# A change to a kernel

A Trainium2 kernel in raw Bass for eight cores. Each change is traced through the code before it is run; then its result is given, and at the end why.

## The inputs

From the reference program:

~~~python
D_MODEL = 2048
BATCH = 1
SEQ = 128
DEPTH = 1
DEC_BATCH = 1
DEC_SEQ = 512
PAST_LEN = 128
GRID_W = 64
D_A = 1024
H_B = 32
HEAD_DIM = 64
D_B = H_B * HEAD_DIM
LORA_W = 96
LORA_A = 96
LORA_G = 256
N_DIR = 2
PEER_HEADS = 8
N_KEYS = 128
N_EXPERTS = N_KEYS * N_KEYS
D_KEY = 256
HALF_KEY = D_KEY // 2
PEER_TOPK = 16
TOKEN_BLOCK = 128
RMS_EPS = 1e-6
GN_EPS = 64e-5
IN_WIDTHS = (D_A, D_A, D_A, D_B, D_B, D_B, LORA_W, LORA_W, LORA_A, LORA_A, LORA_G, D_MODEL, D_MODEL)
D_IN = 3 * D_A + 3 * D_B + 2 * LORA_W + 2 * LORA_A + LORA_G + 2 * D_MODEL
kernel_name = "hybrid_conv_rwkv7_peer_prefix_dit"
_drawn_inputs = setup_inputs
def setup_inputs(seed: int = 0) -> dict:
    key = jax.random.key(seed)
    ks = iter(jax.random.split(key, 32))
    nrm = lambda shape, s: jax.random.normal(next(ks), shape, jnp.float32) * s
    L = DEPTH
    return {
        "x_prompt": nrm((BATCH, SEQ, D_MODEL), 1.0),
        "x_sample": nrm((DEC_BATCH, DEC_SEQ, D_MODEL), 1.0),
        "state_rwkv": nrm((DEC_BATCH, L, N_DIR, H_B, HEAD_DIM, HEAD_DIM), 0.5),
        "c": nrm((DEC_BATCH, D_MODEL), 1.0),
        "c_ctx": nrm((D_MODEL,), 1.0),
        "w_ada": nrm((L, D_MODEL, 6 * D_MODEL), 0.5 * D_MODEL ** -0.5),
        "b_ada": nrm((L, 6 * D_MODEL), 0.01),
        "norm1_g": 1.0 + nrm((L, D_MODEL), 0.1),
        "norm2_g": 1.0 + nrm((L, D_MODEL), 0.1),
        "w_in": nrm((L, D_MODEL, D_IN), D_MODEL ** -0.5),
        "conv_w": nrm((L, 3, D_A), 0.5),
        "w_out_a": nrm((L, D_A, D_MODEL), D_A ** -0.5),
        "w0": nrm((L, N_DIR, D_B), 1.0),
        "w_up": nrm((L, N_DIR, LORA_W, D_B), 0.5 * LORA_W ** -0.5),
        "a0": nrm((L, N_DIR, D_B), 0.1),
        "a_up": nrm((L, N_DIR, LORA_A, D_B), 0.5 * LORA_A ** -0.5),
        "g_up": nrm((L, LORA_G, D_B), LORA_G ** -0.5),
        "k_k": 0.85 + nrm((L, D_B), 0.05),
        "k_a": 1.0 + nrm((L, D_B), 0.05),
        "r_k": nrm((L, H_B, HEAD_DIM), 0.1),
        "ln_g": 1.0 + nrm((L, D_B), 0.1),
        "ln_b": nrm((L, D_B), 0.01),
        "w_o": nrm((L, D_B, D_MODEL), D_B ** -0.5),
        "w_mix": nrm((L, D_MODEL, D_MODEL), D_MODEL ** -0.5),
        "w_q": nrm((L, D_MODEL, PEER_HEADS * D_KEY), D_MODEL ** -0.5),
        "sub_keys": nrm((L, 2, PEER_HEADS, N_KEYS, HALF_KEY), HALF_KEY ** -0.5),
        "u_tab": nrm((L, N_EXPERTS, D_MODEL), D_MODEL ** -0.5),
        "v_tab": nrm((L, N_EXPERTS, D_MODEL), 0.5),
        "final_g": 1.0 + nrm((D_MODEL,), 0.1),
    }
def setup_inputs(seed=0):
    import zlib
    import numpy as np
    out = dict(_drawn_inputs(seed))
    spreads = {}
    factors = {'state_rwkv': 8.0, 'b_ada': 2.871, 'k_k': 26.677, 'ln_g': 4.888, 'ln_b': 47.477}
    for name, (base, spread) in spreads.items():
        noise = np.random.default_rng([zlib.crc32(name.encode()), seed]).standard_normal(out[name].shape)
        drawn = base * np.exp(spread * noise) if base else spread * noise
        out[name] = __import__('jax').numpy.asarray(drawn.astype(out[name].dtype))
    for name, factor in factors.items():
        out[name] = (out[name] * factor).astype(out[name].dtype)
    return out
~~~

## The kernel

This version passes the check below. Parts that the changes do not touch are left out, as marked.

~~~python
from contextlib import ExitStack
import numpy as np
import concourse.bass as bass
from concourse import mybir
F32 = mybir.dt.float32
F32R = mybir.dt.float32r
U32 = mybir.dt.uint32
ALU = mybir.AluOpType
ACT = mybir.ActivationFunctionType
AX = mybir.AxisListType
P = 128
N_CORES = 8
D = 2048
KT = D // P
# ... lines 15 to 23 left out
PEER_HEADS = 8
N_KEYS = 128
TOPK = 16
UK = 8
MOD_EARLY, MOD_PE = 2 * KT, 12
WIDE = P
# ... lines 30 to 33 left out
NO = OWN_S + OWN_P
# ... lines 35 to 54 left out
def halves(ap):
    return ap.rearrange("p (a n) -> p a n", a=2)
# ... lines 57 to 63 left out
        self.hi_done = nc.alloc_semaphore(name + "_hi_done")
        self.lo_done = nc.alloc_semaphore(name + "_lo_done")
        self.used = nc.alloc_semaphore(name + "_used")
    def load(self, sync, r, slot):
        if r:
            sync.wait_ge(self.lo_done, 2 * r + slot - 1)
        sync.dma_start(self.raw[:, slot, :], self.dram[2 * self.order[r] + slot]).then_inc(self.loaded[slot], 16)
# ... lines 71 to 97 left out
    CHUNK, PARTS, PART_SLOTS, ROW_SLOTS, W_SLOTS = 512, 4, 3, 3, 2
# ... lines 99 to 111 left out
        sb = lambda name, *shape, dt=F32: ctx.enter_context(nc.sbuf_tensor("fr_" + name, [P, *shape], dt))
        sem = lambda name: nc.alloc_semaphore("fr_" + name)
        ada, prod, sq = scratch
        rows = sb("rows", ROW_SLOTS, D)
        cond, sig, padded, ident, ones = sb("cond", KT, 2), sb("sig", KT, 2), sb("padded", KT, P), sb("ident", P), sb("ones", P)
# ... lines 117 to 127 left out
        small_loaded, sig_done, zeroed, cond_done = (sem(n) for n in ("small", "sig", "zeroed", "cond_done"))
# ... lines 129 to 133 left out
        part_done, copied, turned, tile_done = (sem(n) for n in ("part_done", "copied", "turned", "tile"))
        gain_done, amp_done, shift_done = (sem(n) for n in ("gain_done", "amp", "shift"))
        chunk_added = sem("chunk_added")
        affine, hi_done, lo_done, used = (sem(n) for n in ("affine", "hi", "lo", "used"))
# ... lines 138 to 140 left out
        block = ctx.enter_context(nc.Block())
# ... lines 142 to 296 left out
        def _(pool):
            def split_weights(u):
                pool.wait_ge(w_hi_done, u + 1)
                if u >= W_SLOTS:
                    pool.wait_ge(used, 2 * (u - W_SLOTS + 1))
                pool.tensor_tensor(packed(w_lo, u), raw_of(u), packed(w_hi, u).bitcast(F32), ALU.subtract
                                   ).then_inc(w_lo_done, 1)
            for u in range(N_W):
                split_weights(u)
# ... lines 306 to 388 left out
    bank, first, end = kind[-1]
# ... lines 390 to 394 left out
def project(nc, io, name, dram, tiles, x_hi, x_lo, order, late=None, mi=None):
    with ExitStack() as ctx:
        sem = lambda n: nc.alloc_semaphore(name + n)
        ws = WeightStream(nc, ctx, name + "_w", dram, order)
# ... lines 399 to 411 left out
        block = ctx.enter_context(nc.Block())
# ... lines 413 to 426 left out
            def _(pool):
                mi.load_constants(pool, io)
                for s in range(2):
                    pool.wait_ge(stored[s], 16 * 3 * PAIRS // 2)
                mi.load_first_group(pool, io)
                pool.wait_ge(mi.group_loaded, 16 * 5 * PAIRS)
        @block.tensor
        def _(pe):
            for r in range(N):
                if r >= 2:
                    pe.wait_ge(copied, r - 1)
                for slot in range(2):
                    ws.products(pe, r, slot, ps[:, r % 2], x_hi, x_lo, tiles[r][1])
# ... lines 440 to 517 left out
        sb = lambda name, *shape: ctx.enter_context(nc.sbuf_tensor("r_" + name, [P, *shape], F32))
        self.masks, self.causal = sb("masks", LEVELS_DONE + 1, TOK), sb("causal", 2, TOK)
        self.ident, self.eye64 = sb("ident", P), sb("eye64", TOK)
# ... lines 521 to 526 left out
        self.const_loaded, self.low_done, self.made = (nc.alloc_semaphore("mi_" + n) for n in ("const", "low", "made"))
        self.group_loaded = nc.alloc_semaphore("mi_group")
    def load_constants(self, pool, io):
        half = lambda f: slice(f * TOK, (f + 1) * TOK)
        const = lambda dst, src: pool.dma_start(dst, src).then_inc(self.const_loaded, 16)
        const(self.kv[:, 0], io["dirs"])
        const(self.low[:].rearrange("p k d t -> p (k d) t"), io["lora"].rearrange("n p t -> p n t"))
        for dst, src in ((self.ident, "ident"), (self.head_ones, "r_head_ones"), (self.par, "r_par"), (self.ends, "ends"),
                         (self.stays, "stays")):
# ... lines 536 to 555 left out
        for part in (self.sel_own[0:TOK], self.sel_c[TOK:P, 0], self.sel_c[0:TOK, 1]):
# ... lines 557 to 568 left out
        def sb(name, *shape, dt=F32):
            return ctx.enter_context(nc.sbuf_tensor("r_" + name, [P, *shape], dt))
        sem = lambda name: nc.alloc_semaphore("r_" + name)
        masks, causal, ident, eye64, lm, head_ones, par = mi.masks, mi.causal, mi.ident, mi.eye64, mi.lm, mi.head_ones, mi.par
# ... lines 573 to 579 left out
        tok = sb("tok", NS, 5, W)
# ... lines 581 to 591 left out
        bank = ctx.enter_context(nc.psum_tensor("r_bank", [P, 6, 512], F32))
# ... lines 593 to 608 left out
        block = ctx.enter_context(nc.Block())
        after = lambda names, i, name: len(names) * i + names.index(name) + 1
# ... lines 611 to 615 left out
        half = lambda f: slice(f * TOK, (f + 1) * TOK)
        cols = lambda c: slice(c * TOK, (c + 1) * TOK)
# ... lines 618 to 622 left out
        both = lambda t: t.rearrange("p (a n) -> p a n", a=2)
# ... lines 624 to 1260 left out
        def _(pool):
            pool.wait_ge(ready, READY)
            for k in range(2):
                prepare_pool(pool, k, 0)
            for i in range(N_GROUPS):
                inverse_pool(pool, i, lambda k: prepare_pool(pool, k, i + 1) if i + 1 < N_GROUPS else None)
# ... lines 1267 to 1304 left out
def finish_rwkv(nc, io, gd, y):
    PIECES = ((0, 6), (6, 12), (12, 16))
    with ExitStack() as ctx:
        sb = lambda s, *shape: ctx.enter_context(nc.sbuf_tensor("f_" + s, [P, *shape], F32))
        sem = lambda s: nc.alloc_semaphore("f_" + s)
        own = sb("own", N_GROUPS, PAIRS, 2, NO)
        head_mean, gain, shift, g_up = sb("head_mean", P), sb("gain", NJ), sb("shift", NJ), sb("g_up", 2, D)
# ... lines 1312 to 1314 left out
        loaded, summed, centred, squared, square_sums, rooted, gate_done, step, log_done = (
            sem(n) for n in ("loaded", "summed", "centred", "squared", "square_sums", "rooted", "gate", "step", "log"))
        block = ctx.enter_context(nc.Block())
# ... lines 1318 to 1322 left out
        def _(sync):
            sync.dma_start(own[:], io["own_out"].rearrange("g p a s t -> p g a s t")).then_inc(loaded, 16)
            for dst, src in ((head_mean, "head_mean"), (gain, "ln_g"), (shift, "ln_b"), (g_up, "g_up"), (eps, "eps")):
                sync.dma_start(dst[:], io[src]).then_inc(loaded, 16)
        @block.gpsimd
        def _(pool):
            pool.memset(y[:, :, NO:], 0.0)
# ... lines 1330 to 1370 left out
class WeightRing:
    SLOTS = 4
    def __init__(self, nc, ctx, dram):
# ... lines 1374 to 1376 left out
        self.used = nc.alloc_semaphore("own_w_used")
        self.first = self.end = self.issued = 0
    def stage(self, count):
        self.first, self.end = self.end, self.end + count
        return self
    def load(self, sync):
        for u in range(self.issued, min(self.end + self.SLOTS, self.count)):
            if u >= self.SLOTS:
                sync.wait_ge(self.used, u - self.SLOTS + 1)
            sync.dma_start(self.raw[:, u % self.SLOTS, :], self.dram[u]).then_inc(self.loaded[u % self.SLOTS], 16)
            self.issued = u + 1
    def wait_used(self, eng, n):
        eng.wait_ge(self.used, self.first + n)
    def product(self, pe, r, out, x, n, first=0, tiles=KT):
        u = self.first + r
        pe.wait_ge(self.loaded[u % self.SLOTS], 16 * (u // self.SLOTS + 1))
        for k in range(tiles):
            w = self.raw[:, u % self.SLOTS, (first + k) * P:(first + k + 1) * P]
            last = pe.matmul(out, w, x[:, k, 0:n], start=(k == 0), stop=(k == tiles - 1))
        return last
def norm_own(nc, io, name, x, n, groups, gain, scale, shift, out, x_dram=None, out_dram=None, stored=None, ws=None):
    QUARTERS, KQ = 4, KT // 4
    with ExitStack() as ctx:
        sb = lambda s, *shape: ctx.enter_context(nc.sbuf_tensor(name + s, [P, *shape], F32))
        sem = lambda s: nc.alloc_semaphore(name + s)
# ... lines 1402 to 1405 left out
        amp_done, rooted, rstd_done, step = sem("amp_done"), sem("rooted"), sem("rstd_done"), sem("step")
        block = ctx.enter_context(nc.Block())
        STEPS = 1 + (2 * len(groups) if scale is not None else 1)
# ... lines 1409 to 1433 left out
        def _(pe):
            pe.wait_ge(loaded, 48)
            for q in range(QUARTERS):
                pe.wait_ge(squared, q + 1)
                for k in range(KQ):
                    last = pe.matmul(ps[:, 0:n], ones[:], sq[:, q % 2, k, :], start=(q == 0 and k == 0),
                                     stop=(q == QUARTERS - 1 and k == KQ - 1))
                last.then_inc(summed, 1)
# ... lines 1442 to 1468 left out
def conv_own(nc, io, ws, h, z_out):
    with ExitStack() as ctx:
        sb = lambda s, *shape: ctx.enter_context(nc.sbuf_tensor("a_" + s, [P, *shape], F32))
        sem = lambda s: nc.alloc_semaphore("a_" + s)
# ... lines 1473 to 1478 left out
        block = ctx.enter_context(nc.Block())
# ... lines 1480 to 1491 left out
        STEPS = 8
        @block.gpsimd
        def _(pool):
            pool.memset(z_out[:, :, NO:], 0.0)
        @block.sync
        def _(sync):
            sync.dma_start(taps[:], io["conv_w"]).then_inc(consts_loaded, 16)
            sync.dma_start(edges[:], io["edges"]).then_inc(consts_loaded, 16)
            ws.load(sync)
        @block.tensor
        def _(pe):
            for j in range(ZT):
                for s in range(3):
                    if j >= 2:
                        pe.wait_ge(*((c_copied, j - 1), (z_done, 2 * (j - 1)), (conv_done, STEPS * (j - 1)))[s])
                    n = WIDE if s == 2 else max(width(j), WIDE)
                    ws.product(pe, 3 * j + s, ps[:, j % 2, s, 0:n], h, n).then_inc(ws.used, 1)
        @block.scalar
        def _(act):
            for j in range(ZT):
                ws.wait_used(act, 3 * j + 1)
                if j >= 2:
                    act.wait_ge(z_done, 2 * (j - 1))
                act.activation(c[:, j % 2, 0:width(j)], ps[:, j % 2, 0, 0:width(j)], ACT.Copy).then_inc(c_copied, 1)
# ... lines 1516 to 1536 left out
def gates_own(nc, io, ws, h, z, gated_a, gate_b, gd):
    UNITS = 5
    with ExitStack() as ctx:
        sem = lambda s: nc.alloc_semaphore("g_" + s)
        ws.stage(UNITS * KT // 2 + 2)
        sig = ctx.enter_context(nc.sbuf_tensor("g_sig", [P, 2, NO], F32))
        ps = ctx.enter_context(nc.psum_tensor("g_ps", [P, 2, 3, 512], F32))
        sig_done, gated = sem("sig"), sem("gated")
        block = ctx.enter_context(nc.Block())
        @block.sync
        def _(sync):
            ws.load(sync)
        @block.tensor
        def _(pe):
            for i in range(KT // 2):
# ... lines 1552 to 1556 left out
                for s in range(2):
                    if i:
                        pe.wait_ge(sig_done, 4 * (i - 1) + 2 * (s + 1))
                    for e in (1, 2):
                        ws.product(pe, UNITS * i + 2 * s + e, ps[:, s, e, 0:WIDE], h, WIDE).then_inc(ws.used, 1)
            pe.wait_ge(sig_done, 2 * KT)
            for e in range(2):
                ws.product(pe, UNITS * KT // 2 + e, ps[:, e, 1, 0:WIDE], h, WIDE).then_inc(ws.used, 1)
# ... lines 1565 to 1577 left out
        def _(dve):
            for n in range(KT):
                s = n % 2
                dve.wait_ge(sig_done, 2 * n + 1)
                dve.tensor_tensor(gated_a[:, n, :], sig[:, s, :], ps[:, s, 0, 0:NO], ALU.mult).then_inc(gated, 1)
def merge_own(nc, io, ws, y, gated_a, gate_b, merged):
    with ExitStack() as ctx:
        sem = lambda s: nc.alloc_semaphore("mg_" + s)
# ... lines 1586 to 1588 left out
        block = ctx.enter_context(nc.Block())
        @block.gpsimd
        def _(pool):
            pool.memset(merged[:, :, NO:], 0.0)
        @block.sync
        def _(sync):
            ws.load(sync)
        @block.tensor
        def _(pe):
            for n in range(KT):
                if n >= 2:
                    pe.wait_ge(gated, n - 1)
                ws.product(pe, n, ps[:, n % 2, 0:WIDE], y, WIDE).then_inc(ws.used, 1)
        @block.vector
        def _(dve):
            for n in range(KT):
                ws.wait_used(dve, n + 1)
                dve.tensor_tensor(merged[:, n, 0:NO], gate_b[:, n, :], ps[:, n % 2, 0:NO], ALU.mult).then_inc(gated, 1)
                dve.wait_ge(gated, n + 1)
                dve.tensor_tensor(merged[:, n, 0:NO], merged[:, n, 0:NO], gated_a[:, n, :], ALU.add).then_inc(summed, 1)
def mix_own(nc, io, ws, merged, gate1, x1):
    with ExitStack() as ctx:
        sem = lambda s: nc.alloc_semaphore("mx_" + s)
# ... lines 1612 to 1614 left out
        block = ctx.enter_context(nc.Block())
        @block.sync
        def _(sync):
            sync.dma_start(x1, io["x_ext"][:, :, 0:NO]).then_inc(x_loaded, 16)
            ws.load(sync)
        @block.tensor
        def _(pe):
            for n in range(KT):
                if n >= 2:
                    pe.wait_ge(added, 2 * (n - 1))
                ws.product(pe, n, ps[:, n % 2, 0:WIDE], merged, WIDE).then_inc(ws.used, 1)
        @block.vector
        def _(dve):
            dve.wait_ge(x_loaded, 16)
            for n in range(KT):
                ws.wait_used(dve, n + 1)
# ... lines 1631 to 1801 stand in the diff
            sem(n) for n in ("spread", "scored", "gelu", "zeroed", "weighed", "out_done", "out_copied", "out_turned", "added"))
# ... lines 1803 to 1817 stand in the diff
                                        ).then_inc(u_loaded[s], 16)
                if t >= SLOTS:
                    pool.wait_ge(out_done, t - SLOTS + 1)
                pool.indirect_dma_start(v[:, s, :], None, io["v_tab"], bass.IndirectOffsetOnAxis(ids[:, t:t + 1], 0)
# ... lines 1822 to 1835 stand in the diff
                    if t == 0:
# ... lines 1837 to 1842 stand in the diff
                        pe.matmul(place, pick_one[:, t % 2, :], h_hi[:, col], start=True, stop=False)
                        last = pe.matmul(place, pick_one[:, t % 2, :], h_lo[:, col], start=False, stop=True)
                    last.then_inc(spread, 1)
# ... lines 1846 to 1866 stand in the diff
                    last = pe.transpose(turned_back(a, b)[:, (k - a) * NO:(k - a + 1) * NO], out_rows[:, k * P:(k + 1) * P],
                                        ident[0:NO, 0:NO])
# ... lines 1869 to 1912 stand in the diff
                    if half or t:
# ... lines 1914 to 1924 stand in the diff
                    dve.tensor_tensor(out[:, a:b, t0:t1], turned_back(a, b).rearrange("p (k t) -> p k t", t=NO)[:, :, t0:t1],
                                      gate2[:, a:b, col:col + 1].to_broadcast((P, b - a, t1 - t0)), ALU.mult).then_inc(added, 1)
            dve.wait_ge(added, 2 * len(PIECES))
            dve.tensor_tensor(x1, x1, out[:], ALU.add).then_inc(added, 1)
def phase(build_phase, nc, *args, **kwargs):
    with nc.cleanup_on_exit():
        build_phase(nc, *args, **kwargs)
def program(nc, io):
    y_stored, state_stored = nc.alloc_semaphore("y_stored"), nc.alloc_semaphore("state_stored")
    with ExitStack() as outer:
        keep = lambda n, *shape: outer.enter_context(nc.sbuf_tensor(n, [P, *shape], F32))
        mod = keep("mod", 6 * KT, 2)
        tiles = lambda q: mod[:, q * KT:(q + 1) * KT, :]
        shift1, scale1, gate1, shift2, scale2, gate2 = (tiles(q) for q in range(6))
        with ExitStack() as mixer:
            with ExitStack() as shared:
                scratch = [shared.enter_context(nc.sbuf_tensor("fr_" + n, [P, *shape], F32))
# ... lines 1942 to 1945 left out
            h_hi = ctx.enter_context(nc.sbuf_tensor("h_hi", [P, KT, NT], F32R))
            with nc.sbuf_tensor("x_in", [P, KT, NT], F32) as x:
                pass
            h_lo = ctx.enter_context(nc.sbuf_tensor("h_lo", [P, KT, NT], F32R))
# ... lines 1950 to 1953 left out
            phase(project, nc, io, "kvr", io["w_kvr"], [kvr[n] for n in order], h_hi, h_lo, order, late=(mod, cond_rows), mi=mi)
            ctx.close()
            phase(rwkv, nc, io, mi, state_stored)
        ws = WeightRing(nc, outer, io["w_own"])
        x1 = keep("x1", KT, NO)
        gated_a, gate_b = keep("gated_a", KT, NO), keep("gate_b", KT, NO)
        gd = keep("gd", 2, NO)
        with nc.sbuf_tensor("h_own", [P, KT, NE], F32) as h_own, nc.sbuf_tensor("z_own", [P, ZT, WIDE], F32) as z_own:
            with nc.sbuf_tensor("x_ext", [P, KT, NE], F32) as x_ext:
                phase(norm_own, nc, io, "n0_", x_ext[:], NE, EXT_GROUPS, io["norm1_g"], scale1, shift1, h_own[:],
                      x_dram=io["x_ext"], ws=ws)
            phase(conv_own, nc, io, ws, h_own, z_own)
            phase(gates_own, nc, io, ws, h_own, z_own, gated_a, gate_b, gd)
        with nc.sbuf_tensor("y_own", [P, KT, WIDE], F32) as y_own, nc.sbuf_tensor("merged", [P, KT, WIDE], F32) as merged:
            phase(finish_rwkv, nc, io, gd, y_own)
            phase(merge_own, nc, io, ws, y_own, gated_a, gate_b, merged)
            phase(mix_own, nc, io, ws, merged, gate1, x1[:])
# ... lines 1971 to 1978 stand in the diff
def column_tiles(w, k=P):
    K, N = w.shape
    return w.reshape(K // P, P, N // k, k).transpose(2, 1, 0, 3)
def units(t):
    n, p, k, m = t.shape
    return t.reshape(n, p, k // UK, UK * m).transpose(0, 2, 1, 3).reshape(-1, P, UK * P)
# ... lines 1985 to 1988 left out
def by_core(x_prompt, x_sample, core, inputs):
    prompt, sample = x_prompt[0], x_sample[0]
    s, p = core * OWN_S, core * OWN_P
    before, after = max(p - 1, 0), min(p + OWN_P, T_PROMPT - 1)
# ... lines 1993 to 1995 left out
    first, last = float(core > 0), float(core < N_CORES - 1)
# ... lines 1997 to 2004 left out
    natural, turned = np.eye(OWN_S), np.eye(OWN_S)[::-1]
# ... lines 2006 to 2015 left out
def layout(x_prompt, x_sample, state_rwkv, c, c_ctx, w_ada, b_ada, norm1_g, norm2_g, w_in, conv_w,
# ... lines 2017 to 2021 left out
    pe_part, rows = w_ada[0][:, :MOD_PE * P], w_ada[0][:, MOD_PE * P:]
# ... lines 2023 to 2028 left out
    part = [w[:, a:b] for a, b in zip(cuts[:-1], cuts[1:])]
# ... lines 2030 to 2057 left out
    f["iota"] = np.tile(np.arange(P, dtype=np.float32), (P, 1))
# ... lines 2059 to 2069 left out
    io = {n: nc.dram_tensor("in_" + n, a.shape, mybir.dt.from_np(a.dtype), kind="ExternalInput").ap()
          for n, a in {**shared, **own[0]}.items()}
    for n, shape in SCRATCH.items():
        io[n] = nc.dram_tensor("s_" + n, shape, F32, kind="Internal").ap()
    for n, shape in OUTPUTS.items():
        io[n] = nc.dram_tensor("out_" + n, shape, F32, kind="ExternalOutput").ap()
# ... lines 2076 to 2083 left out
~~~

## The check

Each version is built for the chip and then run in the instruction-level simulator with its race detector on. The run must end, and the outputs must be finite and agree with the reference within bounds. A version can fail by a data race, a semaphore race, a deadlock, NaN or inf, wrong values, a read of memory that it has not written, or a refusal by the build. The simulator fills memory that was never written with NaN and refuses most reads of bytes that still belong to an earlier tile.

## Change 1, to the kernel above

~~~diff
--- before.py
+++ after.py
@@ -1631,171 +1631,50 @@
                 for col, t0, t1 in OWN_GROUPS:
                     dve.scalar_tensor_tensor(x1[:, n, t0:t1], ps[:, n % 2, t0:t1], gate1[:, n, col:col + 1],
                                              x1[:, n, t0:t1], ALU.mult, ALU.add).then_inc(added, 1)
-def top_experts(nc, io, ws, h2, picks):
-    H = PEER_HEADS
+GROUPS_OF_HEADS, TURN_AT, EXP_AT = 2, 14, {5: 0, 8: 1, 11: 2, 13: 3}
+def select_experts(nc, io, ws, h2, picks, x1, gate2):
+    H, G = PEER_HEADS, GROUPS_OF_HEADS
     LOWEST = -3.4e38
-    NB = 1
+    SLOTS = 4
+    HALF_D = D // 2
+    HG = H // G
+    NPK = P // G
+    NR = NO // G
+    STEPS = G * NR
     with ExitStack() as ctx:
         tok = lambda n, *shape, dt=F32: ctx.enter_context(nc.sbuf_tensor("t_" + n, [NO, *shape], dt))
-        sem = lambda n: nc.alloc_semaphore("t_" + n)
-        ws.stage(2 * H)
-        keys = ctx.enter_context(nc.sbuf_tensor("t_keys", [P, 2 * H, N_KEYS], F32))
-        q = ctx.enter_context(nc.sbuf_tensor("t_q", [P, 2, NO], F32))
-        iota, scores, rest = tok("iota", TOPK), tok("scores", 2, NB, N_KEYS), tok("rest", NB, N_KEYS)
-        val, idx, idx_f = tok("val", 2, NB, TOPK), tok("idx", 2, NB, TOPK, dt=U32), tok("idx_f", 2, NB, TOPK)
-        cand, cand_rest = tok("cand", NB, TOPK * TOPK), tok("cand_rest", NB, TOPK * TOPK)
-        top, pos = tok("top", NB, TOPK), tok("pos", NB, TOPK, dt=U32)
-        ab, ab_f = tok("ab", 2, NB, TOPK, dt=U32), tok("ab_f", 2, NB, TOPK)
-        chosen = tok("chosen", 2, NB * TOPK, TOPK)
-        carrier = tok("carrier", TOPK)
-        res, total = tok("res", 3, NB, TOPK), tok("total", NB)
-        q_ps = ctx.enter_context(nc.psum_tensor("t_q_ps", [P, 2, 512], F32))
-        s_ps = ctx.enter_context(nc.psum_tensor("t_s_ps", [P, 2, 512], F32))
-        const_loaded, q_copied, scored, s_copied, ranked = (
-            sem("const"), sem("q_copied"), sem("scored"), sem("s_copied"), sem("ranked"))
-        step, shifted, exp_done, widened = sem("step"), sem("shifted"), sem("exp"), sem("widened")
-        block = ctx.enter_context(nc.Block())
-        @block.gpsimd
-        def _(pool):
-            pool.memset(h2[:, :, NO:], 0.0).then_inc(widened, 1)
-        @block.sync
-        def _(sync):
-            sync.dma_start(keys[:], io["sub_keys"]).then_inc(const_loaded, 16)
-            sync.dma_start(iota[:], io["iota"][0:NO, 0:TOPK]).then_inc(const_loaded, 16)
-            ws.load(sync)
-        @block.tensor
-        def _(pe):
-            pe.wait_ge(const_loaded, 32)
-            pe.wait_ge(widened, 1)
-            def scores_of(r):
-                pe.wait_ge(q_copied, r + 1)
-                if r >= 2:
-                    pe.wait_ge(s_copied, r - 1)
-                pe.matmul(s_ps[0:NO, r % 2, 0:N_KEYS], q[:, r % 2, :], keys[:, r, :], start=True, stop=True
-                          ).then_inc(scored, 1)
-            for r in range(2 * H):
-                if r >= 2:
-                    pe.wait_ge(q_copied, r - 1)
-                ws.product(pe, r, q_ps[:, r % 2, 0:WIDE], h2, WIDE).then_inc(ws.used, 1)
-                if r >= 1:
-                    scores_of(r - 1)
-            scores_of(2 * H - 1)
-        def exp_of(act, i):
-            act.wait_ge(shifted, i + 1)
-            act.activation(res[:, 2], top[:], ACT.Exp).then_inc(exp_done, 1)
-        @block.scalar
-        def _(act):
-            for r in range(2 * H):
-                half = r % 2
-                ws.wait_used(act, r + 1)
-                if r >= 2:
-                    act.wait_ge(scored, r - 1)
-                act.activation(q[:, half, :], q_ps[:, half, 0:NO], ACT.Copy).then_inc(q_copied, 1)
-                act.wait_ge(scored, r + 1)
-                if r >= 2:
-                    act.wait_ge(ranked, r - 1)
-                act.activation(scores[:, half, 0], s_ps[0:NO, half, 0:N_KEYS], ACT.Copy).then_inc(s_copied, 1)
-                if r % 2 and r >= 3:
-                    exp_of(act, r // 2 - 1)
-            exp_of(act, H - 1)
-        @block.vector
-        def _(dve):
-            STEPS = 20
-            def body(i):
-                done, used = [0], [0]
-                def wait_apart(semaphore, value):
-                    dve.wait_ge(semaphore, value)
-                    dve.tensor_copy(carrier[:, used[0]:used[0] + 1], iota[:, 0:1])
-                    used[0] += 1
-                def after_steps():
-                    wait_apart(step, STEPS * i + done[0])
-                def finish(instruction):
-                    done[0] += 1
-                    instruction.then_inc(step, 1)
-                def rank(v, n, src, left):
-                    for b in range(NB):
-                        last = dve.max(v[:, b, 0:8], src[:, b, :])
-                    finish(last)
-                    after_steps()
-                    for b in range(NB):
-                        dve.max_index(n[:, b, 0:8], v[:, b, 0:8], src[:, b, :])
-                    for b in range(NB):
-                        last = dve.match_replace(left[:, b, :], v[:, b, 0:8], src[:, b, :], LOWEST)
-                    finish(last)
-                    after_steps()
-                    for b in range(NB):
-                        last = dve.max(v[:, b, 8:16], left[:, b, :])
-                    finish(last)
-                    after_steps()
-                    for b in range(NB):
-                        last = dve.max_index(n[:, b, 8:16], v[:, b, 8:16], left[:, b, :])
-                    return last
-                for half in range(2):
-                    wait_apart(s_copied, 2 * i + half + 1)
-                    rank(val[:, half], idx[:, half], scores[:, half], rest).then_inc(ranked, 1)
-                dve.wait_ge(ranked, 2 * i + 2)
-                grid = (NO, NB, TOPK, TOPK)
-                pairs = lambda t: t.rearrange("p b (x y) -> p b x y", x=TOPK)
-                finish(dve.tensor_tensor(pairs(cand[:]), val[:, 0, :, :, None].to_broadcast(grid),
-                                         val[:, 1, :, None, :].to_broadcast(grid), ALU.add))
-                after_steps()
-                finish(rank(top, pos, cand, cand_rest))
-                dve.wait_ge(step, STEPS * i + done[0])
-                dve.tensor_scalar(ab[:, 0], pos[:], 4, None, ALU.logical_shift_right)
-                finish(dve.tensor_scalar(ab[:, 1], pos[:], TOPK - 1, None, ALU.bitwise_and))
-                finish(dve.tensor_tensor(cand[:, :, 0:TOPK], top[:], top[:, :, 0:1].to_broadcast((NO, NB, TOPK)),
-                                         ALU.subtract))
-                dve.tensor_copy(idx_f[:], idx[:])
-                dve.wait_ge(step, STEPS * i + done[0])
-                dve.tensor_copy(top[:], cand[:, :, 0:TOPK]).then_inc(shifted, 1)
-                finish(dve.tensor_copy(ab_f[:], ab[:]))
-                dve.wait_ge(step, STEPS * i + done[0])
-                flat = (NO, NB * TOPK, TOPK)
-                for n in range(2):
-                    last = dve.tensor_tensor(chosen[:, n], iota[:, None, :].to_broadcast(flat),
-                                             ab_f[:, n].rearrange("p b k -> p (b k)")[:, :, None].to_broadcast(flat),
-                                             ALU.is_equal)
-                finish(last)
-                dve.wait_ge(step, STEPS * i + done[0])
-                for n in range(2):
-                    view = chosen[:, n].rearrange("p (b k) m -> p b k m", b=NB)
-                    last = dve.tensor_tensor(view, view, idx_f[:, n, :, None, :].to_broadcast(grid), ALU.mult)
-                finish(last)
-                dve.wait_ge(step, STEPS * i + done[0])
-                dve.tensor_reduce(res[:, 0:2].rearrange("p n b k -> p (n b k)"),
-                                  chosen[:].rearrange("p n s m -> p (n s) m"), AX.X, ALU.add)
-                dve.wait_ge(exp_done, i + 1)
-                finish(dve.tensor_reduce(total[:], res[:, 2], AX.X, ALU.add))
-                dve.wait_ge(step, STEPS * i + done[0])
-                finish(dve.reciprocal(total[:], total[:]))
-                dve.wait_ge(step, STEPS * i + done[0])
-                finish(dve.tensor_tensor(res[:, 2], res[:, 2], total[:, :, None].to_broadcast((NO, NB, TOPK)), ALU.mult))
-                dve.wait_ge(step, STEPS * i + done[0])
-                finish(dve.tensor_copy(picks[:, :, i, :], res[:].rearrange("p n b k -> p (n b) k")))
-                assert done[0] == STEPS, done
-            dve.wait_ge(const_loaded, 32)
-            for i in range(0, H):
-                body(i)
-def experts_own(nc, io, h2, picks, x1, gate2):
-    SLOTS = 4
-    HALF_D = D // 2
-    with ExitStack() as ctx:
         sb = lambda s, *shape, dt=F32: ctx.enter_context(nc.sbuf_tensor("e_" + s, [P, *shape], dt))
         sem = lambda s: nc.alloc_semaphore("e_" + s)
-        ident = sb("ident", P)
-        ids_f = ctx.enter_context(nc.sbuf_tensor("e_ids_f", [NO, P], F32))
-        ids, weights = sb("ids", NO, dt=U32), sb("weights", NO)
+        ws.stage(2 * H)
+        keys, q, ident = sb("keys", 2 * H, N_KEYS), sb("q", 2, NO), sb("ident", P)
+        iota, scores, rest = tok("iota", TOPK), tok("scores", 2 * H, N_KEYS), tok("rest", N_KEYS)
+        val, idx, idx_f = tok("val", 2, TOPK), tok("idx", 2, TOPK, dt=U32), tok("idx_f", 2, TOPK)
+        cand, cand_rest = tok("cand", TOPK * TOPK), tok("cand_rest", TOPK * TOPK)
+        top, pos, shift = tok("top", TOPK), tok("pos", TOPK, dt=U32), tok("shift", TOPK)
+        ab, ab_f = tok("ab", 2, TOPK, dt=U32), tok("ab_f", 2, TOPK)
+        chosen, place = tok("chosen", 2, TOPK, TOPK), tok("place", 2, TOPK)
+        soft, total, carrier = tok("soft", 2, TOPK), tok("total", 1), tok("carrier", TOPK)
+        ids_f = tok("ids_f", G, NPK)
+        ids, weights = sb("ids", STEPS, dt=U32), sb("weights", STEPS, G)
         h_hi, h_lo, pick_one = sb("h_hi", D, dt=F32R), sb("h_lo", D, dt=F32R), sb("pick_one", 2, P, dt=F32R)
         u, v = sb("u", SLOTS, D), sb("v", SLOTS, D)
         prod = sb("prod", HALF_D)
-        score, hidden = sb("score", NO, 2), sb("hidden", NO)
-        act_out = sb("act", 2, 2 * NO - 1)
-        out_rows = ctx.enter_context(nc.sbuf_tensor("e_out_rows", [NO, D], F32))
+        score, hidden = sb("score", STEPS, 2), sb("hidden", STEPS)
+        CENTRE = NR - 1
+        act_out = sb("act", 2, NO + NR - 1)
+        out_rows = tok("out_rows", D)
         out = sb("out", KT, NO)
         h_ps = ctx.enter_context(nc.psum_tensor("e_h_ps", [P, 2, HALF_D], F32))
         o_ps = ctx.enter_context(nc.psum_tensor("e_o_ps", [P, 4, 512], F32))
-        const_loaded, ids_done, turned, ids_ready, weights_ready = (
-            sem("const"), sem("ids"), sem("turned"), sem("ids_ready"), sem("weights_ready"))
+        q_ps = lambda r: h_ps[:, 0, (r % 2) * 512:(r % 2) * 512 + WIDE]
+        s_ps = h_ps[0:NO, 1, 0:N_KEYS]
+        turned_at = lambda g: 512 if g == 0 else 0
+        ids_ps = lambda g: h_ps[:, 1, turned_at(g):turned_at(g) + NR]
+        weights_ps = lambda g: h_ps[:, 1, turned_at(g) + NR:turned_at(g) + 2 * NR]
+        const_loaded, ident_loaded, q_copied, scored_keys, s_copied = (
+            sem(n) for n in ("const", "ident_loaded", "q_copied", "scored_keys", "s_copied"))
+        step, shifted, exp_done, widened, normed = (sem(n) for n in ("step", "shifted", "exp", "widened", "normed"))
+        turned, ids_ready, weights_ready = (sem(n) for n in ("turned", "ids_ready", "weights_ready"))
         h_turned, hi_done, lo_done, one_ready = sem("h_turned"), sem("hi"), sem("lo"), sem("one_ready")
         u_loaded, v_loaded = ([sem(f"{t}_loaded{s}") for s in range(SLOTS)] for t in "uv")
         spread, scored, gelu_done, zeroed, weighed, out_done, out_copied, out_turned, added = (
@@ -1803,15 +1682,25 @@
         block = ctx.enter_context(nc.Block())
         PIECES = ((0, 6), (6, 12), (12, 16))
         turned_back = lambda a, b: h_ps[:].rearrange("p a n -> p (a n)")[:, a // 6 * 512:a // 6 * 512 + (b - a) * NO]
+        PARTS = 5
+        part_at = lambda t: (HG + t // PARTS, t % PARTS) if t < (H - HG) * PARTS else None
+        ids_at = lambda t: (t + 1) // (HG * PARTS) if t < (H - HG) * PARTS and (t + 1) % (HG * PARTS) == 0 else None
+        assert all(ids_at(g * HG * PARTS - 1) == g and g * HG * PARTS - 1 < g * NR - SLOTS for g in range(1, G))
         @block.sync
         def _(sync):
-            sync.dma_start(ident[:], io["ident"]).then_inc(const_loaded, 16)
+            sync.dma_start(keys[:], io["sub_keys"]).then_inc(const_loaded, 16)
+            sync.dma_start(iota[:], io["iota"][0:NO, 0:TOPK]).then_inc(const_loaded, 16)
+            sync.dma_start(ident[:], io["ident"]).then_inc(ident_loaded, 16)
+            ws.load(sync)
         @block.gpsimd
         def _(pool):
+            pool.memset(h2[:, :, NO:], 0.0).then_inc(widened, 1)
+            pool.memset(weights[:], 0.0).then_inc(zeroed, 1)
             pool.memset(act_out[:], 0.0).then_inc(zeroed, 1)
-            pool.wait_ge(ids_ready, 1)
-            for t in range(NO):
+            for t in range(STEPS):
                 s = t % SLOTS
+                if t % NR == 0:
+                    pool.wait_ge(ids_ready, t // NR + 1)
                 if t >= SLOTS:
                     pool.wait_ge(scored, 2 * (t - SLOTS + 1))
                 pool.indirect_dma_start(u[:, s, :], None, io["u_tab"], bass.IndirectOffsetOnAxis(ids[:, t:t + 1], 0)
@@ -1822,14 +1711,39 @@
                                         ).then_inc(v_loaded[s], 16)
         @block.tensor
         def _(pe):
-            pe.wait_ge(const_loaded, 16)
-            pe.wait_ge(ids_done, 2)
-            pe.transpose(o_ps[:, 0, 0:NO], ids_f[:], ident[0:NO, 0:NO])
-            pe.transpose(o_ps[:, 1, 0:NO], picks[:, 2].rearrange("p h k -> p (h k)"), ident[0:NO, 0:NO]
-                         ).then_inc(turned, 1)
-            for k in range(KT):
-                last = pe.transpose(h_ps[:, k // 8, (k % 8) * P:(k % 8 + 1) * P], h2[:, k, :], ident[:])
-            last.then_inc(h_turned, 1)
+            pe.wait_ge(const_loaded, 32)
+            pe.wait_ge(widened, 1)
+            def scores_of(r):
+                pe.wait_ge(q_copied, r + 1)
+                if r >= 1:
+                    pe.wait_ge(s_copied, r)
+                pe.matmul(s_ps, q[:, r % 2, :], keys[:, r, :], start=True, stop=True).then_inc(scored_keys, 1)
+            def turn_picks(g):
+                pe.wait_ge(normed, (g + 1) * HG)
+                flat = picks[:, 2, g * HG:(g + 1) * HG, :].rearrange("p h k -> p (h k)")
+                for j in range(G):
+                    rows = slice(j * NPK, (j + 1) * NPK)
+                    of_token = ident[0:NO, j * NR:(j + 1) * NR]
+                    pe.matmul(ids_ps(g)[rows, :], ids_f[:, g, :], of_token, start=True, stop=True)
+                    last = pe.matmul(weights_ps(g)[rows, :], flat, of_token, start=True, stop=True)
+                last.then_inc(turned, 1)
+            for r in range(2 * H):
+                if r >= 2:
+                    pe.wait_ge(q_copied, r - 1)
+                ws.product(pe, r, q_ps(r), h2, WIDE).then_inc(ws.used, 1)
+                if r >= 1:
+                    scores_of(r - 1)
+                if r == 3:
+                    pe.wait_ge(ident_loaded, 16)
+                    for k in range(KT):
+                        last = pe.transpose(o_ps[:, k // 4, (k % 4) * P:(k % 4 + 1) * P], h2[:, k, :], ident[:])
+                    last.then_inc(h_turned, 1)
+                if r == TURN_AT:
+                    turn_picks(0)
+            scores_of(2 * H - 1)
+            pe.wait_ge(s_copied, 2 * H)
+            pe.wait_ge(ids_ready, 1)
+            pe.wait_ge(weights_ready, 1)
             def spread_h(t):
                 pe.wait_ge(one_ready, t + 1)
                 for half in range(2):
@@ -1837,6 +1751,11 @@
                         pe.wait_ge(lo_done, 2)
                     else:
                         pe.wait_ge(scored, 2 * t - 1 + half)
+                    if half and t and ids_at(t - 1):
+                        g = ids_at(t - 1)
+                        turn_picks(g)
+                        pe.wait_ge(ids_ready, g + 1)
+                        pe.wait_ge(weights_ready, g + 1)
                     for c in range(2):
                         col = slice(half * HALF_D + c * 512, half * HALF_D + (c + 1) * 512)
                         place = h_ps[:, half, c * 512:(c + 1) * 512]
@@ -1846,21 +1765,19 @@
             def combine(t):
                 pe.wait_ge(v_loaded[t % SLOTS], 16 * (t // SLOTS + 1))
                 pe.wait_ge(weighed, t + 1)
-                if t == 0:
-                    pe.wait_ge(ids_ready, 1)
-                    pe.wait_ge(weights_ready, 1)
+                first = CENTRE - t % NR
                 for c in range(4):
-                    last = pe.matmul(o_ps[0:NO, c, :], act_out[:, t % 2, NO - 1 - t:2 * NO - 1 - t],
-                                     v[:, t % SLOTS, c * 512:(c + 1) * 512], start=(t == 0), stop=(t == NO - 1))
+                    last = pe.matmul(o_ps[0:NO, c, :], act_out[:, t % 2, first:first + NO],
+                                     v[:, t % SLOTS, c * 512:(c + 1) * 512], start=(t == 0), stop=(t == STEPS - 1))
                 last.then_inc(out_done, 1)
             spread_h(0)
-            for t in range(NO):
-                if t + 1 < NO:
+            for t in range(STEPS):
+                if t + 1 < STEPS:
                     spread_h(t + 1)
                 if t >= 1:
                     combine(t - 1)
-            combine(NO - 1)
-            pe.wait_ge(scored, 2 * NO)
+            combine(STEPS - 1)
+            pe.wait_ge(scored, 2 * STEPS)
             for n, (a, b) in enumerate(PIECES):
                 pe.wait_ge(out_copied, min(2 * n + 2, 4))
                 for k in range(a, b):
@@ -1869,44 +1786,151 @@
                 last.then_inc(out_turned, 1)
         @block.scalar
         def _(act):
-            act.wait_ge(turned, 1)
-            act.activation(weights[:], o_ps[:, 1, 0:NO], ACT.Copy).then_inc(weights_ready, 1)
-            act.wait_ge(h_turned, 1)
-            for half in range(2):
-                act.activation(h_hi[:, half * HALF_D:(half + 1) * HALF_D], h_ps[:, half, :], ACT.Copy).then_inc(hi_done, 1)
-            for t in range(NO):
+            def exp_of(i):
+                act.wait_ge(shifted, i + 1)
+                if i >= 2:
+                    act.wait_ge(normed, i - 1)
+                act.activation(soft[:, i % 2], shift[:], ACT.Exp).then_inc(exp_done, 1)
+            def take_weights(g):
+                act.wait_ge(ids_ready, g + 1)
+                act.wait_ge(zeroed, 1)
+                for j in range(G):
+                    rows = slice(j * NPK, (j + 1) * NPK)
+                    last = act.activation(weights[rows, g * NR:(g + 1) * NR, j], weights_ps(g)[rows, :], ACT.Copy)
+                last.then_inc(weights_ready, 1)
+            for r in range(2 * H):
+                ws.wait_used(act, r + 1)
+                if r >= 2:
+                    act.wait_ge(scored_keys, r - 1)
+                act.activation(q[:, r % 2, :], q_ps(r)[:, 0:NO], ACT.Copy).then_inc(q_copied, 1)
+                act.wait_ge(scored_keys, r + 1)
+                act.activation(scores[:, r], s_ps, ACT.Copy).then_inc(s_copied, 1)
+                if r == 4:
+                    act.wait_ge(h_turned, 1)
+                    for half in range(2):
+                        act.activation(halves(h_hi[:, half * HALF_D:(half + 1) * HALF_D]),
+                                       o_ps[:, 2 * half:2 * half + 2, :], ACT.Copy).then_inc(hi_done, 1)
+                if r in EXP_AT:
+                    exp_of(EXP_AT[r])
+                if r == TURN_AT:
+                    take_weights(0)
+            for t in range(STEPS):
                 act.wait_ge(scored, 2 * t + 2)
                 act.activation(hidden[:, t:t + 1], score[:, t, 0:1], ACT.Gelu_apprx_tanh, bias=score[:, t, 1:2]
                                ).then_inc(gelu_done, 1)
-            act.wait_ge(out_done, NO)
+                if part_at(t) and part_at(t)[1] == 3:
+                    exp_of(part_at(t)[0])
+                if ids_at(t):
+                    take_weights(ids_at(t))
+            act.wait_ge(out_done, STEPS)
             for c in range(4):
                 act.activation(out_rows[:, c * 512:(c + 1) * 512], o_ps[0:NO, c, :], ACT.Copy).then_inc(out_copied, 1)
         @block.vector
         def _(dve):
-            flat = lambda n: picks[:, n].rearrange("p h k -> p (h k)")
-            dve.tensor_scalar(ids_f[:], flat(0), float(N_KEYS), None, ALU.mult).then_inc(ids_done, 1)
-            dve.wait_ge(ids_done, 1)
-            dve.tensor_tensor(ids_f[:], ids_f[:], flat(1), ALU.add).then_inc(ids_done, 1)
-            dve.wait_ge(turned, 1)
-            dve.tensor_copy(ids[:], o_ps[:, 0, 0:NO]).then_inc(ids_ready, 1)
+            done = [0]
+            used = [0]
+            def wait_apart(semaphore, value):
+                dve.wait_ge(semaphore, value)
+                dve.tensor_copy(carrier[:, used[0] % TOPK:used[0] % TOPK + 1], iota[:, 0:1])
+                used[0] += 1
+            def finish(instruction):
+                done[0] += 1
+                instruction.then_inc(step, 1)
+            def rank(v, n, src, left):
+                finish(dve.max(v[:, 0:8], src))
+                wait_apart(step, done[0])
+                dve.max_index(n[:, 0:8], v[:, 0:8], src)
+                finish(dve.match_replace(left[:], v[:, 0:8], src, LOWEST))
+                wait_apart(step, done[0])
+                finish(dve.max(v[:, 8:16], left[:]))
+                wait_apart(step, done[0])
+                finish(dve.max_index(n[:, 8:16], v[:, 8:16], left[:]))
+            def rank_keys(i, half):
+                wait_apart(s_copied, 2 * i + half + 1)
+                rank(val[:, half], idx[:, half], scores[:, 2 * i + half], rest)
+            grid = (NO, TOPK, TOPK)
+            pairs = lambda t: t[:].rearrange("p (x y) -> p x y", x=TOPK)
+            def rank_pairs(i):
+                dve.wait_ge(step, done[0])
+                finish(dve.tensor_tensor(pairs(cand), val[:, 0, :, None].to_broadcast(grid),
+                                         val[:, 1, None, :].to_broadcast(grid), ALU.add))
+                wait_apart(step, done[0])
+                rank(top, pos, cand[:], cand_rest)
+            def places_of(i):
+                dve.wait_ge(step, done[0])
+                if i >= 1:
+                    dve.wait_ge(exp_done, i)
+                dve.tensor_tensor(shift[:], top[:], top[:, 0:1].to_broadcast((NO, TOPK)), ALU.subtract).then_inc(shifted, 1)
+                dve.tensor_scalar(ab[:, 0], pos[:], 4, None, ALU.logical_shift_right)
+                dve.tensor_copy(idx_f[:], idx[:])
+                finish(dve.tensor_scalar(ab[:, 1], pos[:], TOPK - 1, None, ALU.bitwise_and))
+                dve.wait_ge(step, done[0])
+                finish(dve.tensor_copy(ab_f[:], ab[:]))
+                dve.wait_ge(step, done[0])
+                for n in range(2):
+                    last = dve.tensor_tensor(chosen[:, n], iota[:, None, :].to_broadcast(grid),
+                                             ab_f[:, n, :, None].to_broadcast(grid), ALU.is_equal)
+                finish(last)
+                dve.wait_ge(step, done[0])
+                for n in range(2):
+                    last = dve.tensor_tensor(chosen[:, n], chosen[:, n], idx_f[:, n, None, :].to_broadcast(grid), ALU.mult)
+                finish(last)
+            def settle(i):
+                dve.wait_ge(step, done[0])
+                finish(dve.tensor_reduce(place[:].rearrange("p n k -> p (n k)"),
+                                         chosen[:].rearrange("p n s m -> p (n s) m"), AX.X, ALU.add))
+                dve.wait_ge(exp_done, i + 1)
+                finish(dve.tensor_reduce(total[:], soft[:, i % 2], AX.X, ALU.add))
+                dve.wait_ge(step, done[0])
+                finish(dve.reciprocal(total[:], total[:]))
+                dve.wait_ge(step, done[0] - 1)
+                finish(dve.tensor_copy(picks[:, 0:2, i, :], place[:]))
+                dve.wait_ge(step, done[0] - 1)
+                finish(dve.tensor_tensor(picks[:, 2, i, :], soft[:, i % 2], total[:].to_broadcast((NO, TOPK)), ALU.mult))
+                dve.wait_ge(step, done[0])
+                instruction = dve.scalar_tensor_tensor(ids_f[:, i // HG, i % HG * TOPK:(i % HG + 1) * TOPK], picks[:, 0, i, :],
+                                                       float(N_KEYS), picks[:, 1, i, :], ALU.mult, ALU.add)
+                instruction.then_inc(normed, 1)
+            def part_of(i, part):
+                if part < 2:
+                    rank_keys(i, part)
+                elif part == 2:
+                    rank_pairs(i)
+                elif part == 3:
+                    places_of(i)
+                else:
+                    settle(i)
+            def take_ids(g):
+                dve.wait_ge(turned, g + 1)
+                dve.tensor_copy(ids[:, g * NR:(g + 1) * NR], ids_ps(g)).then_inc(ids_ready, 1)
+            dve.wait_ge(const_loaded, 32)
+            for i in range(HG):
+                for part in range(PARTS):
+                    part_of(i, part)
+            take_ids(0)
             for half in range(2):
                 dve.wait_ge(hi_done, half + 1)
                 cols = slice(half * HALF_D, (half + 1) * HALF_D)
-                dve.tensor_tensor(h_lo[:, cols], h_ps[:, half, :], h_hi[:, cols].bitcast(F32), ALU.subtract
-                                  ).then_inc(lo_done, 1)
-            dve.wait_ge(const_loaded, 16)
-            dve.wait_ge(weights_ready, 1)
-            dve.wait_ge(zeroed, 1)
+                dve.tensor_tensor(halves(h_lo[:, cols]), o_ps[:, 2 * half:2 * half + 2, :],
+                                  halves(h_hi[:, cols].bitcast(F32)), ALU.subtract).then_inc(lo_done, 1)
+            dve.wait_ge(ident_loaded, 16)
+            dve.wait_ge(zeroed, 2)
             def make_one(t):
-                dve.tensor_copy(pick_one[:, t % 2, :], ident[:, t:t + 1].to_broadcast((P, P))).then_inc(one_ready, 1)
+                r = t % NR
+                of_step = ident[:, r:r + (G - 1) * NR + 1:NR]
+                dve.tensor_copy(pick_one[:, t % 2, :].rearrange("p (j n) -> p j n", j=G),
+                                of_step[:, :, None].to_broadcast((P, G, NPK))).then_inc(one_ready, 1)
             def weigh(t):
                 dve.wait_ge(gelu_done, t + 1)
+                if t % NR == 0:
+                    dve.wait_ge(weights_ready, t // NR + 1)
                 if t >= 2:
                     dve.wait_ge(out_done, t - 1)
-                dve.tensor_tensor(act_out[:, t % 2, NO - 1:NO], hidden[:, t:t + 1], weights[:, t:t + 1], ALU.mult).then_inc(weighed, 1)
+                dve.tensor_tensor(act_out[:, t % 2, CENTRE:CENTRE + (G - 1) * NR + 1:NR], hidden[:, t:t + 1].to_broadcast((P, G)),
+                                  weights[:, t, :], ALU.mult).then_inc(weighed, 1)
             make_one(0)
             make_one(1)
-            for t in range(NO):
+            for t in range(STEPS):
                 dve.wait_ge(u_loaded[t % SLOTS], 16 * (t // SLOTS + 1))
                 for half in range(2):
                     dve.wait_ge(spread, 2 * t + 1 + half)
@@ -1914,11 +1938,15 @@
                         dve.wait_ge(scored, 2 * t + half)
                     dve.tensor_tensor_reduce(prod[:], u[:, t % SLOTS, half * HALF_D:(half + 1) * HALF_D], h_ps[:, half, :],
                                              1.0, 0.0, ALU.mult, ALU.add, score[:, t, half:half + 1]).then_inc(scored, 1)
-                if t + 2 < NO:
+                if t + 2 < STEPS:
                     make_one(t + 2)
                 if t >= 1:
                     weigh(t - 1)
-            weigh(NO - 1)
+                if part_at(t):
+                    part_of(*part_at(t))
+                if ids_at(t):
+                    take_ids(ids_at(t))
+            weigh(STEPS - 1)
             for n, (a, b) in enumerate(PIECES):
                 dve.wait_ge(out_turned, n + 1)
                 for col, t0, t1 in OWN_GROUPS:
@@ -1971,8 +1999,7 @@
         with (nc.sbuf_tensor("h2", [P, KT, WIDE], F32) as h2,
               nc.sbuf_tensor("picks", [NO, 3, PEER_HEADS, TOPK], F32) as picks):
             phase(norm_own, nc, io, "n2_", x1[:], NO, OWN_GROUPS, io["norm2_g"], scale2, shift2, h2[:, :, 0:NO])
-            phase(top_experts, nc, io, ws, h2, picks)
-            phase(experts_own, nc, io, h2, picks, x1[:], gate2)
+            phase(select_experts, nc, io, ws, h2, picks, x1[:], gate2)
         with nc.sbuf_tensor("y_out", [P, KT, NO], F32) as y_out:
             phase(norm_own, nc, io, "nf_", x1[:], NO, OWN_GROUPS, io["final_g"], None, None, y_out[:],
                   out_dram=io["y"], stored=y_stored)
~~~

### Trace

**Step 1. Hunks.**
- Hunk 1 merges `top_experts` and `experts_own` into `select_experts`. New tiles: `scores` with 16 rows, `shift`, `place`, `soft`, `ids_f [80,2,64]`, `weights [128,80,2]`, `act_out [128,2,119]`. `q_ps`, `s_ps`, `ids_ps` and `weights_ps` become views of `h_ps`; semaphores `normed`, `ident_loaded` and `scored_keys` are new.
- Hunk 2 adds `part_at`, `ids_at`, new DMAs and memsets, and changes the gather loop.
- Hunks 3 to 5 rebuild the PE stream: scoring, `turn_picks`, shifted combine.
- Hunk 6 rebuilds ACT and DVE: `exp_of`, `take_weights`, head parts, `make_one`, `weigh`.
- Hunk 7 extends the DVE loop with parts and `take_ids`. Hunk 8 swaps the call.

**Step 2. Numbers and space.** NO = 64 + 16 = 80, G = 2, HG = 4, NPK = 64, NR = 40, STEPS = 80. `h_ps` is four banks (call them 0-3) and `o_ps` four (4-7), filling PSUM exactly. In SBUF the phase takes about 125 KiB (u and v 64, h_hi and h_lo 16, keys 8, scores 8, out_rows 8, out 5, prod 4, the rest small). The printed outer tiles add roughly 60, the weight ring at 32 among them. That is near 185 against 208 usable, so there is room. The assert evaluates `ids_at(19) == 1` and 19 < 36, and holds.

**Step 3. Does the two-token step compute the same sum?** `turn_picks(g)` multiplies `ids_f[:, g, :]` (K=80, M=64) by `ident[0:NO, j*40:(j+1)*40]` into rows j*64 to j*64+63, so partition j*64+pk, column n holds token j*40+n. `make_one(t)` takes identity columns r and r+40, each repeated 64 times, so spread row j*64+pk is h of token r+40j. For t=0 these are 0 and 40; for t=39, 39 and 79, slice `39:80:40`; t=40 restarts at r=0 with the second head group. `weights` is filled only at `[rows of j, t, j]`, the other column staying zero from the memset. `weigh` writes `act_out` columns 39 and 79. With `first = 39 - r`, output row r reads column 39 and row r+40 reads 79. The last index is 39+79 = 118, inside 119. The sum over both groups is right.

**Step 4. Scoring banks.** `q_ps(r)` is bank r%2; PE rewrites it after `pe.wait_ge(q_copied, r - 1)`, which covers ACT's copy r-2. `s_ps` is bank 2, now single. Can PE overwrite scores while ACT reads? `scores_of(r)` waits `s_copied >= r`: copies 0 to r-1 done. `q` is reused on ACT after `scored_keys >= r-1`. `h2` transposes go to banks 4-7 at r=3, after `ident_loaded`; ACT reads them at r=4, DVE later after `hi_done`. `combine(0)` follows `spread_h(0)` in PE order, which waits `lo_done >= 2`. Every reuse has its wait.

**Step 5. Bank 3 for group 0.** PE writes `ids_ps(0)` at 512:552 and `weights_ps(0)` at 552:592 of half 1. The PSUM page of the Trainium skill says two engines' reads of one bank and quadrant collide as well. `take_ids` waits `turned`, and `take_weights` begins with `act.wait_ge(ids_ready, g + 1)`, so ACT reads after DVE's read completes. PE waits `ids_ready` and `weights_ready` before the first spread. The four matmuls use start=True on disjoint columns or quadrants with nothing accumulating later, so clearing written bits loses no data.

**Step 6. Does the prologue deadlock?** At r=14 PE issues product 14, `scores_of(13)`, then `turn_picks(0)`, waiting `normed >= 4`. That needs `settle(3)`, hence `exp_done` 4, given by ACT at r=13. ACT r=13 first waits `scored_keys >= 14`, which `scores_of(13)` gives before the turn. `exp_of(3)` waits `shifted` 4 and `normed` 2; DVE gets there with `s_copied` 8 and `exp_done` 3 (ACT r=11). ACT r=14 waits `scored_keys` 15, issued by PE at r=15 after the turn, and only then `take_weights(0)`, which DVE's `take_ids(0)` satisfies. No cycle exists here.

**Step 7. The middle turn, t=19 and 20.** PE at loop 19 enters `spread_h(20)`; at half 1 it waits `scored >= 40`, so banks 2 and 3 are free, then `turn_picks(1)` writes bank 2 columns 0:80 after `normed >= 8`. DVE at t=19 does both reductions, `make_one(21)`, `weigh(18)` and `settle(7)`. `weigh(18)` needs `out_done >= 17`, that is combine(16), issued at PE loop 17. `settle(7)` needs `exp_done` 8, which ACT gives at t=18 after `shifted` 8. DVE then takes ids, ACT finishes gelu 19 and takes weights, and PE proceeds. Pool waits `ids_ready >= 2` only at t=40. That interlock resolves.

**Step 8. DVE read-after-write and reuse.** The skill's Vector page says DRAIN does not make a same-engine read-after-write safe, so each needs a wait. In `rank`, every dependent pair is split by `wait_apart(step, done[0])`. In `settle`, steps d+1 (place), d+2 (total) and d+3 (reciprocal) run; the picks copy waits `done-1` = d+2, covering place. The multiply then waits d+4-1 = d+3, covering the reciprocal. `ids_f` waits the full count, so `normed` implies picks[2] has landed. `shift` is rewritten after `exp_done >= i`; `soft[:, i%2]` after `normed >= i-1`, meaning head i-2 settled. `carrier` columns repeat after 16 uses, with step waits between. All are covered.

**Step 9. First writers and operand rules.** Could off-diagonal `weights` be read unwritten? Pool memsets it, ACT waits `zeroed >= 1`, DVE `zeroed >= 2`. The Pool increments come in instruction order, since completion needs all eight cores and each core runs in order. `pick_one` reuse: DVE has waited both spreads of t before `make_one(t+2)`. `act_out` reuse has `out_done >= t-1`. Mixed DVE instructions take at most one PSUM tensor, and two-input SBUF operands start at partition 0. ACT's access at partitions 64-127 matches source and destination. GpSimd touches SBUF only. Local `place` in `spread_h` does not shadow the tile inside `settle`.

**Step 10. Tail.** PE waits `scored >= 160` before reusing `h_ps`; ACT copies `o_ps` after `out_done >= 80`. The six `added` increments still match the final wait.

**Step 11. Weighing.** No printed line yields a fault. The riskiest access is `turn_picks(1)` writing bank 2 in mid-stream, closed by `pe.wait_ge(scored, 2 * t - 1 + half)` at t=20, half 1, and by the two ready waits after it. What risk remains is builder acceptance of stepped slices and 64-column output tiles, which no printed line contradicts. The forecast is a pass.

Verdict before the run: it passes the check (chance of passing: 85 in 100).

### Result

The version passed the check. It also gave the right result on a Trainium2 chip.

## Why change 1 passed

A near version failed with a data race:

~~~text
PsumBankConflict: PSUM bank conflict (core 0): Activation READ(e_h_ps) and the earlier DVE READ(e_h_ps) both use PSUM bank 3, partitions 0-31, and nothing orders them: the earlier instruction is DVE instruction #1671 and engine Activation is only synchronized with DVE instructions through #1670.
Prior Instruction I-25564 : DVE TensorCopy wait:S[e_turned]>=1 out=[dt.uint32@e_ids_set:[[80, 128], [1, 40]]] in=[dt.float32@e_h_ps_set+1536:[[2048, 128], [1, 40]]]  update:S[e_ids_ready]++1
[cut]
~~~

From that version to this one:

~~~diff
--- before.py
+++ after.py
@@ -1793,5 +1793,5 @@
                 act.activation(soft[:, i % 2], shift[:], ACT.Exp).then_inc(exp_done, 1)
             def take_weights(g):
-                act.wait_ge(turned, g + 1)
+                act.wait_ge(ids_ready, g + 1)
                 act.wait_ge(zeroed, 1)
                 for j in range(G):
~~~

The near version broke at the hand-over after `turn_picks`. It puts ids and weights side by side in one bank: `ids_ps(0)` starts at column 512 of half 1 and `weights_ps(0)` at 552, both in bank 3. DVE's `take_ids` reads one and ACT's `take_weights` reads the other, on the same partitions.

The PSUM page of the Trainium skill states the deciding rule: two engines on one bank and quadrant at once collide, reads against reads included, even at disjoint columns. The message applies the same rule.

In the near version DVE waited for `turned`, and ACT for `turned` and Pool's early `zeroed`; neither waited for the other, so nothing ordered the two reads. The message names the DVE TensorCopy waiting `S[e_turned]>=1`, at offset 1536 (bank 3) and 40 columns wide, and an Activation READ synchronized only through the DVE instruction before it.

The line that differs, `act.wait_ge(ids_ready, g + 1)`, hangs on the increment of that very copy, so ACT starts after DVE's read has completed. Group 1, in bank 2, uses the same functions and the same wait. No cycle arises: `take_ids` needs only `turned`, which PE gives without waiting for ACT's `take_weights` of that group.

The trace in hindsight. The forecast was right. Step 5 decided it: it cited read-against-read collisions and closed them with `ids_ready`, the very line in which the near version differs. Recounted: `scored >= 40` at t=20, half 1; `settle(7)` at t=19; `out_done >= 17` from combine(16); `act_out` width 119; 160 increments of `scored` in all.

Step 2's 64 + 16 rests on left-out definitions; the message's 80-element row of ids and 40 columns agree with STEPS = 80 and NR = 40. Its outer space total is an estimate. The pass settles step 11's builder doubts about stepped slices and 64-column tiles. Step 11 named group 1's write as riskiest; the near run shows the shared read of group 0 failing instead. The chip run was also right.

To carry over. When a change puts two results for different engines into one PSUM bank and quadrant, check that the second reader is ordered after the first reader's completion, since a shared wait on the producer alone leaves the two reads unordered.
